# A change to a kernel

A Trainium2 kernel in raw Bass for eight cores. Each change is traced through the code before it is run; then its result is given, and at the end why.

## The inputs

From the reference program:

~~~python
D_MODEL = 1024
BATCH = 1
SEQ = 1024
DEPTH = 1
PLE_DIM = 256
EPS = 1e-6
RG_WIDTH = 512
RG_BLOCKS = 8
RG_BLOCK_DIM = RG_WIDTH // RG_BLOCKS
RG_CONV = 4
RG_C = 8.0
FOX_HEADS = 8
FOX_HEAD_DIM = 64
FOX_WIDTH = FOX_HEADS * FOX_HEAD_DIM
FOX_QBLOCK = 128
FOX_F_BIAS = 3.0
ML_HEADS = 4
ML_HEAD_DIM = 128
ML_WIDTH = ML_HEADS * ML_HEAD_DIM
ML_CHUNK = 128
ML_F_BIAS = 3.0
MIX_WIDTH = RG_WIDTH + FOX_WIDTH + ML_WIDTH
IN_SIZES = (RG_WIDTH, RG_WIDTH,
            FOX_WIDTH, FOX_WIDTH, FOX_WIDTH, FOX_HEADS, FOX_WIDTH,
            ML_WIDTH, ML_WIDTH, ML_WIDTH, ML_HEADS, ML_HEADS, ML_WIDTH, ML_WIDTH)
IN_WIDTH = sum(IN_SIZES)
kernel_name = "hybrid_rglru_fox_mlstm_parallel_heads"
_drawn_inputs = setup_inputs
def setup_inputs(seed: int = 0) -> dict:
    key = jax.random.key(seed)
    ks = jax.random.split(key, 20)
    def nrm(k, shape, scale):
        return scale * jax.random.normal(k, shape, jnp.float32)
    u = jax.random.uniform(ks[10], (DEPTH, RG_WIDTH), jnp.float32, minval=0.9, maxval=0.999)
    a0 = u ** (1.0 / RG_C)
    rg_lambda = jnp.log(a0) - jnp.log1p(-a0)
    return {
        "x": nrm(ks[0], (BATCH, SEQ, D_MODEL), 1.0),
        "p": nrm(ks[1], (DEPTH, BATCH, SEQ, PLE_DIM), 1.0),
        "norm_g": 1.0 + nrm(ks[2], (DEPTH, D_MODEL), 0.02),
        "w_in": nrm(ks[3], (DEPTH, D_MODEL, IN_WIDTH), D_MODEL ** -0.5),
        "rg_conv_w": nrm(ks[4], (DEPTH, RG_CONV, RG_WIDTH), RG_CONV ** -0.5),
        "rg_conv_b": nrm(ks[5], (DEPTH, RG_WIDTH), 0.01),
        "rg_wa": nrm(ks[6], (DEPTH, RG_BLOCKS, RG_BLOCK_DIM, RG_BLOCK_DIM), RG_BLOCK_DIM ** -0.5),
        "rg_ba": nrm(ks[7], (DEPTH, RG_WIDTH), 0.01),
        "rg_wx": nrm(ks[8], (DEPTH, RG_BLOCKS, RG_BLOCK_DIM, RG_BLOCK_DIM), RG_BLOCK_DIM ** -0.5),
        "rg_bx": nrm(ks[9], (DEPTH, RG_WIDTH), 0.01),
        "rg_lambda": rg_lambda,
        "fox_b_f": FOX_F_BIAS + nrm(ks[11], (DEPTH, FOX_HEADS), 0.5),
        "fox_q_g": 1.0 + nrm(ks[12], (DEPTH, FOX_HEAD_DIM), 0.02),
        "fox_k_g": 1.0 + nrm(ks[13], (DEPTH, FOX_HEAD_DIM), 0.02),
        "ml_b_i": nrm(ks[14], (DEPTH, ML_HEADS), 0.5),
        "ml_b_f": ML_F_BIAS + nrm(ks[15], (DEPTH, ML_HEADS), 0.5),
        "w_out": nrm(ks[16], (DEPTH, MIX_WIDTH, D_MODEL), (MIX_WIDTH ** -0.5) * ((2 * DEPTH) ** -0.5)),
        "ple_norm_g": 1.0 + nrm(ks[17], (DEPTH, D_MODEL), 0.02),
        "w_ple_gate": nrm(ks[18], (DEPTH, D_MODEL, D_MODEL), D_MODEL ** -0.5),
        "w_ple": nrm(ks[19], (DEPTH, PLE_DIM, D_MODEL), 0.5 * PLE_DIM ** -0.5),
    }
def setup_inputs(seed=0):
    import zlib
    import numpy as np
    out = dict(_drawn_inputs(seed))
    spreads = {}
    factors = {'rg_conv_b': 4.632,
     'rg_ba': 64.0,
     'rg_bx': 64.0,
     'fox_b_f': 25.064,
     'fox_q_g': 8.0,
     'fox_k_g': 8.0,
     'ml_b_f': 21.477,
     'ple_norm_g': 64.0}
    for name, (base, spread) in spreads.items():
        noise = np.random.default_rng([zlib.crc32(name.encode()), seed]).standard_normal(out[name].shape)
        drawn = base * np.exp(spread * noise) if base else spread * noise
        out[name] = __import__('jax').numpy.asarray(drawn.astype(out[name].dtype))
    for name, factor in factors.items():
        out[name] = (out[name] * factor).astype(out[name].dtype)
    return out
~~~

## The kernel

This version passes the check below. Parts that the changes do not touch are left out, as marked.

~~~python
from contextlib import ExitStack
import concourse.bass as bass
from concourse import mybir
ALU = mybir.AluOpType
ACT = mybir.ActivationFunctionType
AX_X = mybir.AxisListType.X
F32 = mybir.dt.float32
FR = mybir.dt.float32r
CORES = 8
P = 128
S = 1024
D = 1024
KD = D // P
HALF = 512
NB = S // P
OWN = NB - 1
OWN0 = OWN * P
# ... lines 18 to 20 left out
KB = 1024
# ... lines 22 to 24 left out
FOX_H, FOX_D = 8, 64
FOX_R = FOX_D + 1
ML_H = 4
CH = 128
CV = CH + 2
NG = 16
ALL_GROUPS = ("fox_v", "rg_x", "ml_a", "ml_b", "fox_k")
OWN_GROUPS = ("ml_q", "fox_q", "ml_o", "ml_gate", "rg_gate", "fox_gate")
RING, OWN_RING = 10, 4
N_MAIN = KD * len(ALL_GROUPS)
TAIL = [("in", 4, k) for k in range(4, KD)] + [("in", 5, k) for k in range(KD)]
TAIL += [("w_out", r, h) for r in (8, 9, 10, 11, 0, 1, 2, 3, 4, 5) for h in range(2)]
TAIL += [("w_out", r, h) for h in range(2) for r in (6, 7)]
N_TAIL = len(TAIL)
H_ORDER = [i // 2 + KD // 2 * (i % 2) for i in range(KD)]
GATE = [(r, h) for r in H_ORDER[:4] for h in range(2)] + [(r, h) for h in range(2) for r in H_ORDER[4:]]
EARLY, N_LATE = 2, 10
LATE = [("w_gate", r, h) for r, h in GATE[:N_LATE]]
LOW_POOL = (2, 4, 6, 8)
LOW_DVE = tuple(n for n in range(N_LATE) if n not in LOW_POOL)
TAIL += [("w_gate", r, h) for r, h in GATE[N_LATE:]]
T_GATE = N_MAIN + N_TAIL
N_GATE = len(TAIL) - N_TAIL
TAIL_LAST = {3: 1, KD + 3: 2}
SPLIT_AT = {0: (2,), 1: (3,), 3: (4,), 4: (5,), 7: (6, 7), 10: (8, 9), 11: (10, 11), 12: (12, 13), **{n - 1: (n,) for n in range(14, N_TAIL)}}
OWN_STEPS = [("in", g, k) for g in range(4) for k in range(KD)] + [("in", 4, k) for k in range(4)]
O_RG, O_PLE = 4 * KD, len(OWN_STEPS)
OWN_STEPS += [("ple", h, k) for h in range(2) for k in range(KP)]
BESIDE = [("own", O_RG + j) for j in range(4)] + [("tail", n) for n in range(N_TAIL)]
N_BESIDE = len(BESIDE) - 4
OWN_LAST = {KD * g + KD - 1: g + 1 for g in range(4)}
OWN_AT = {
    1: {1: 0, 3: 1, 5: 2, 7: 3, 11: 4, 14: 5, 17: 6, 20: 7},
    2: {7 + 3 * i: 8 + i for i in range(KD)},
# ... lines 59 to 67 stand in the diff
N_PRM = 58
G_BIAS, G_VALID, G_PAD, G_KEEP = 0, 16, 24, 32
G_Q, G_K = 96, 160
# ... lines 71 to 115 left out
def hybrid(nc, io):
    ctx = ExitStack()
    with ctx:
        BASE = 16512
        top = nc.sbuf_usable_end
        ctx.enter_context(nc.sbuf_tensor("arena", [P, (top - BASE - 96) // 4], F32))
# ... lines 122 to 127 left out
        def sem(name):
            return ctx.enter_context(nc.semaphore(name))
        xh = at("xh", [P, KD, S], FR, 0)
        xl = at("xl", [P, KD, S], FR, 32 * KB)
# ... lines 132 to 140 left out
        RK = o
# ... lines 142 to 147 left out
        keys = at("keys", [FOX_R, FOX_H, S], F32, RK)
# ... lines 149 to 153 left out
        RV = RK + 32 * KB
        xn = [at(f"xn{i}", [P, D], F32, RV + 4 * KB * i) for i in range(4)]
        vals = at("vals", [P, NB, HALF], F32, RV)
        yh = [at(f"yh{i}", [P, 4, P], FR, 4 * KB * i) for i in range(3)]
        yl = [at(f"yl{i}", [P, 4, P], FR, 32 * KB + 4 * KB * i) for i in range(3)]
        x_own = [at(f"x_own{h}", [P, HALF], F32, (20 + 4 * h) * KB) for h in range(2)]
        RB = RV + 16 * KB
        wg = at("wg", [P, KD, 96], FR, RB)
        wg_raw = at("wg_raw", [P, KD, NG], F32, RB + 3 * KB)
        gx = at("gx", [96, S], F32, RB + 4224)
        dg = at("dg", [P, NB, P], F32, RB + 8 * KB + 256)
        kn = [at(f"kn{i}", [P, FOX_H * FOX_D], F32, RB + 2112 * i) for i in range(2)]
        sq = at("sq", [P, HALF], F32, RB + 4224)
        tok = at("tok", [P, HALF], F32, RB + 4224 + 2 * KB)
        tokg = at("tokg", [P, HALF], F32, RB + 4224 + 4 * KB)
        probs = at("probs", [P, S], F32, RB)
        probsT = [[at(f"probsT{i}{r}", [P, 4, P], F32, o) for r, o in enumerate(places)]
                  for i, places in enumerate(((RB + 4 * KB, RB + 6 * KB), (56 * KB, 60 * KB)))]
        mg_t = at("mg_t", [P, HALF], F32, RB + 8 * KB)
        foxT = at("foxT", [P, 4, P], F32, RB + 8 * KB)
        fox_o = at("fox_o", [P, HALF], F32, RB + 10 * KB)
        ht = at("ht", [P, D], F32, RB + 4 * KB)
        th = at("th", [P, D], F32, RB + 8 * KB)
        o = RB + 12 * KB + 256
        cst = at("cst", [P, 4, P], F32, o)
        ident, mask, tri, ones = [cst[:, i, :] for i in range(4)]
# ... lines 180 to 192 left out
        fox_max = at("fox_max", [P, FOX_H], F32, o + 704)
        fox_den = at("fox_den", [P, FOX_H], F32, o + 736)
# ... lines 195 to 216 left out
        fox_g = at("fox_g", [P, HALF], F32, o)
# ... lines 218 to 225 left out
        ml_e = at("ml_e", [P, ML_H, CH], F32, o)
# ... lines 227 to 231 left out
        o += 6 * KB
        rstd_row = at("rstd_row", [P, S], F32, o)
        qT = at("qT", [P, FOX_H, P], F32, o)
# ... lines 235 to 242 stand in the diff
        l_prm, l_cst, l_wad, l_gc, l_wg, l_pT, l_xo, l_out, l_row = [sem(n) for n in (
            "params_loaded", "consts_loaded", "rg_weights_loaded", "gate_consts_loaded", "gate_weights_loaded", "p_loaded",
            "own_x_loaded", "out_saved", "keys_last_row_moved")]
# ... lines 246 to 252 left out
        s_ou, s_os, s_tu = sem("own_unit_done"), sem("own_chunk_used"), sem("tail_unit_done")
# ... lines 254 to 256 left out
        s_sc, s_pt, s_av = sem("scores_done"), sem("probs_transposed"), sem("fox_head_done")
        s_okt, s_osc, s_oin = sem("own_k_transposed"), sem("own_scores_done"), sem("own_part_done")
        s_st, s_ix, s_yt = sem("ml_state_added"), sem("ml_inter_done"), sem("y_transposed")
# ... lines 260 to 264 left out
        s_ci, s_ra, s_vs, s_ea = sem("rg_conv_begun"), sem("rg_act"), sem("values_saved"), sem("ml_exponents_done")
        s_sq, s_ka, s_qs, s_ot = sem("squares_done"), sem("keys_saved_act"), sem("qT_saved"), sem("own_gate_act")
        s_tr = sem("own_T_saved")
        s_ex, s_p1 = sem("probs_done"), sem("probsT_saved_act")
        s_mv, s_mc, s_kTs, s_ins = sem("ml_v_ready"), sem("ml_state_saved"), sem("own_kT_saved"), sem("own_part_saved")
        s_gTs = sem("fox_gateT_saved")
# ... lines 271 to 277 left out
        s_kq, s_kn, s_kd = sem("k_norm_steps"), sem("k_normalised"), sem("keys_saved_dve")
        s_og, s_vo = sem("own_gates"), sem("ones_set")
        s_mx, s_nm, s_p0 = sem("fox_max"), sem("fox_minus_max"), sem("probsT_saved_dve")
        s_mk, s_oe, s_md = sem("ml_k_ready"), sem("own_scores_weighted"), sem("ml_out_steps")
        s_fo, s_yl, s_pTl = sem("fox_out_steps"), sem("y_lo"), sem("pT_lo")
        s_h, s_hr, s_hl, s_fin = sem("h_ready"), sem("h_rstd_steps"), sem("hT_lo"), sem("final_steps")
        s_yr, s_qn = sem("y_rg_ready"), sem("q_normalised")
# ... lines 285 to 351 left out
        def _(g):
# ... lines 353 to 358 left out
            for j in range(len(OWN_STEPS)):
                i = j % OWN_RING
                g.wait_ge(l_own[i], 16 * (j // OWN_RING + 1))
                if j == O_PLE:
                    g.wait_ge(s_sc, 2)
# ... lines 364 to 370 left out
        def _(pe):
            mm = nc.tensor.matmul
            tp = nc.tensor.transpose
            def step(bank, st_h, st_l, mv_h, mv_l, first, last):
                mm(bank, st_h, mv_h, start=first, stop=False)
                mm(bank, st_h, mv_l, start=False, stop=False)
                return mm(bank, st_l, mv_h, start=False, stop=last)
            def half(h):
                return slice(h * HALF, (h + 1) * HALF)
# ... lines 380 to 395 left out
            def rstd_rows():
                pe.wait_ge(l_cst, 16)
                pe.wait_ge(s_dg, 1)
                for h, bank in enumerate((pT, pC)):
                    pe.wait_ge(s_vs, 4 + h)
                    mm(bank[:, :], ones, dg[:, 4 * h:4 * h + 4, :].rearrange("p b t -> p (b t)"), start=True, stop=True)\
                        .then_inc(s_rp, 1)
            def own(j):
                pe.wait_ge(s_osp, j + 1)
# ... lines 405 to 412 stand in the diff
                if kind == "own":
                    own(n)
                    return
                pe.wait_ge(s_msp, N_MAIN + n + 1)
                hi, lo = slot(("main", N_MAIN + n))
                name, a, b = TAIL[n]
# ... lines 419 to 428 stand in the diff
                        last.then_inc(s_wo, 1)
                        return
                last.then_inc(s_tu if n in TAIL_LAST else s_ts, 1)
            def ple_step(h, k):
# ... lines 433 to 439 stand in the diff
                last = step((pO, pV)[h][:, :], pT_h[:, k, :], pT_l[:, k, :], hi[:, :], lo[:, :], k == 0, k == KP - 1)
                if k == KP - 1:
                    last.then_inc(s_pl, 1)
            def rg_step(u, k):
# ... lines 444 to 447 left out
                if k == 0:
                    pe.wait_ge(*((s_vs, u + 1) if u < 2 else (s_zx, u - 1)))
                hi, lo = slot(("main", n))
# ... lines 451 to 456 left out
            def main(g, unit, k, b):
# ... lines 458 to 460 left out
                if k == 0:
# ... lines 462 to 469 left out
                    else:
                        pe.wait_ge(s_kn, unit - 1)
                ts = slice(b * P, (b + 1) * P)
                bank = FOX_K_BANK[unit] if g == 4 else pA[unit % 2]
# ... lines 474 to 479 left out
            def rg_gates(c, h):
                if c == 0 and h == 0:
                    pe.wait_ge(l_wad, 16)
                    pe.wait_ge(s_vs, NB)
# ... lines 484 to 504 left out
            def gate_sums():
# ... lines 506 to 510 left out
                mm(pV[:, 96:128], ones, logs[:, 64:96], start=True, stop=True).then_inc(s_gs, 1)
            def gate_maxima():
# ... lines 513 to 515 left out
                tp(pV[0:96, 384:512], col_c[:, :], ident).then_inc(s_gs, 1)
            def gate_spread():
# ... lines 518 to 521 left out
                mm(pV[:, 388:392], peak[0:ML_H, :], ident[0:ML_H, 0:ML_H], start=True, stop=True).then_inc(s_gb, 1)
            def q_transposes():
                pe.wait_ge(s_kn, 1)
# ... lines 525 to 534 left out
            def k_transposes(b):
                pe.wait_ge(s_kn, b + 2)
                if b < 2:
                    pe.wait_ge(s_ra, RA * (RG_T - 1) + 3 + b)
                else:
                    pe.wait_ge(s_ka, b - 1)
                    pe.wait_ge(s_kd, b - 1)
                for i in range(4):
                    at = b % 2 * HALF + i * P
                    last = tp(pS[:, at:at + P], kn[(b + 1) % 2][:, i * P:(i + 1) * P], ident)
                last.then_inc(s_kt, 1)
            def scores(h):
                if h == 0:
                    pe.wait_ge(s_ka, NB)
# ... lines 549 to 582 stand in the diff
                pe.wait_ge(s_mk, NB * q + 1)
                pe.wait_ge(*after)
                for i in range(2):
                    last = tp(pT[:, i * P:(i + 1) * P], kw[0][:, i, :], ident)
                last.then_inc(s_okt, 1)
            def own_scores(q, after):
                pe.wait_ge(s_kTs, q + 1)
                pe.wait_ge(*after)
                for i in range(2):
                    last = mm(pT[:, i * P:(i + 1) * P], own_kT[:, i, :], ml_qT[:, 2 * q + i, :], start=True, stop=True)
# ... lines 593 to 600 left out
            def state(q, b):
# ... lines 602 to 606 left out
                if b == 0 and q == 1:
                    pe.wait_ge(s_mc, 1)
# ... lines 609 to 611 left out
                for i in range(2):
                    last = mm(pC[:, i * CV:(i + 1) * CV], kw[unit % 2][:, i, :], vt[unit % 2][:, i, :], start=False,
                              stop=(b == OWN - 1 and i == 1))
                last.then_inc(s_st, 1)
            def inter(q, after):
                pe.wait_ge(s_mc, q + 1)
                pe.wait_ge(*after)
                for i in range(2):
                    last = mm(pT[:, i * CV:(i + 1) * CV], ml_qT[:, 2 * q + i, :], ml_c[:, i, :], start=True, stop=True)
# ... lines 621 to 640 stand in the diff
                    unit, k = divmod(i, KD)
                    for job in extra.get(i, ()):
                        job()
# ... lines 644 to 662 left out
            extra = {
# ... lines 664 to 676 left out
            extra = {
                3: [lambda: state(0, OWN - 1)],
                7: [lambda: inter(0, (s_qs, 2))],
                15: [lambda: own_k_transposes(1, (s_md, 2))],
# ... lines 681 to 683 left out
            for b in range(OWN - 1):
                extra.setdefault(KD * (b + 2) + 6, []).append(lambda b=b: state(1, b))
            phase(3, before, extra)
            extra = {KD * (b + 1) + 7: [lambda b=b: k_transposes(b)] for b in range(NB - 1)}
# ... lines 688 to 701 stand in the diff
                beside(i)
            def h_transposes(r):
                pe.wait_ge(s_h, r + 1)
                for i in range(4):
                    k = 4 * r + i
                    last = tp((pT, pC)[r][:, i * P:(i + 1) * P], ht[:, k * P:(k + 1) * P], ident)
# ... lines 708 to 714 left out
            for m, (k, h) in enumerate(GATE):
                n = H_ORDER.index(k)
                if m < N_LATE:
                    pe.wait_ge(*((s_lsp, LOW_POOL.index(m) + 1) if m in LOW_POOL else (s_lsd, LOW_DVE.index(m) + 1)))
                    hi, lo = slot(("late", m))
                else:
                    pe.wait_ge(s_msp, T_GATE + m - N_LATE + 1)
                    hi, lo = slot(("main", T_GATE + m - N_LATE))
# ... lines 723 to 727 left out
        def _(act):
            af = nc.scalar.activation
            def half(h):
                return slice(h * HALF, (h + 1) * HALF)
            act.dma_start(prm[:, :], io["prm"]).then_inc(l_prm, 16)
            nc.scalar.preload_act_table_set("natural_log_exp_and_others")
            def main_hi(*chunks):
                for n in chunks:
                    i = n % RING
                    act.wait_ge(l_main[i], 16 * (n // RING + 1))
                    af(main_h[i][:, :], main_raw[i][:, :], ACT.Copy).then_inc(s_mh, 1)
# ... lines 739 to 841 left out
            for h in range(ML_H):
                af(ml_e[:, h, :], ml_e[:, h, :], ACT.Exp, bias=lw[:, h, OWN:NB], scale=-1.0).then_inc(s_ea, 1)
# ... lines 844 to 847 left out
            af(tok[:, :], pO[:, :], ACT.Identity, scale=r_own).then_inc(s_ot, 1)
            def squares(bank, count, value, n):
# ... lines 850 to 852 left out
                af(sq[:, :], bank[:, :], ACT.Square).then_inc(s_sq, 1)
            def inverse_roots(n):
                rs = hs[:, 2 * (n % 2) + 1, :]
                act.wait_ge(s_kq, 2 * n + 2)
                if n > 1:
                    act.wait_ge(s_kn, n - 1)
                af(rs, hs[:, 2 * (n % 2), :], ACT.Ln).then_inc(s_kr, 1)
                act.wait_ge(s_kr, 2 * n + 1)
                af(rs, rs, ACT.Exp, scale=-0.5).then_inc(s_kr, 1)
            def gate_parts(done, bank, value, tanh):
                act.wait_ge(*done)
                af(value[:, :], bank[:, :], ACT.Identity, scale=r_own).then_inc(s_ot, 1)
                af(tanh[:, :], bank[:, :], ACT.Tanh, scale=half_r[:, OWN:OWN + 1]).then_inc(s_ot, 1)
            def queries_out():
                act.wait_ge(s_qt, 1)
                af(qT[0:FOX_D, 0:FOX_H:2, :], pT[0:FOX_D, :].rearrange("p (h t) -> p h t", t=P), ACT.Copy).then_inc(s_qs, 1)
            def keys_out(b):
# ... lines 870 to 872 left out
                af(keys[0:FOX_D, 0:FOX_H:2, b * P:(b + 1) * P],
                   pS[0:FOX_D, b % 2 * HALF:(b % 2 + 1) * HALF].rearrange("p (h t) -> p h t", t=P), ACT.Copy).then_inc(s_ka, 1)
            def ml_values(q, unit):
# ... lines 876 to 878 left out
                elif unit > 2 or q:
# ... lines 880 to 882 left out
                b = OWN if unit == 0 else unit - 1
                af(vt[unit % 2][:, :, 0:CH], pA[unit % 2][:, 2 * CH:].rearrange("p (h e) -> p h e", e=CH), ACT.Identity,
                   scale=rstd[:, b:b + 1]).then_inc(s_mv, 1)
# ... lines 886 to 901 stand in the diff
                af(own_kT[:, :, :].rearrange("p h t -> p (h t)"), pT[:, 0:2 * CH], ACT.Copy).then_inc(s_kTs, 1)
            def own_part_out(q):
                act.wait_ge(s_oin, q + 1)
                af(ml_n[:, 2 * q:2 * q + 2, :].rearrange("p h e -> p (h e)"), pT[:, 0:2 * CV], ACT.Copy).then_inc(s_ins, 1)
            def state_out(q):
# ... lines 907 to 909 left out
                af(ml_c[:, :, :].rearrange("p h e -> p (h e)"), pC[:, 0:2 * CV], ACT.Copy).then_inc(s_mc, 1)
            def y_out(wait, to, bank):
                act.wait_ge(*wait)
                af(to.rearrange("p e t -> p (e t)"), bank, ACT.Copy).then_inc(s_yh, 1)
            act.wait_ge(s_mqt, 1)
            af(ml_qT[:, :, :].rearrange("p h t -> p (h t)"), pT[:, :], ACT.Copy).then_inc(s_tr, 1)
# ... lines 916 to 951 left out
            for b in range(NB):
                if b == 6:
                    act.wait_ge(s_ou, 4)
                    af(mg_t[:, :], pO[:, :], ACT.Tanh, scale=half_r[:, OWN:OWN + 1]).then_inc(s_ot, 1)
# ... lines 956 to 960 left out
                if b == 2:
                    act.wait_ge(s_ou, 3)
                    af(ml_og[:, :], pO[:, :], ACT.Tanh, scale=half_r[:, OWN:OWN + 1]).then_inc(s_ot, 1)
                    nc.scalar.preload_act_table_set("natural_log_exp_and_others")
                if b == 4:
                    act.wait_ge(s_st, 2 * OWN)
                    act.dma_start(pT_raw[:, :, :], io["pT"].rearrange("(k q) t -> q k t", q=P)).then_inc(l_pT, 16)
                if b == 5:
                    act.wait_ge(l_pT, 16)
                    af(pT_h[:, :, :], pT_raw[:, :, :], ACT.Copy).then_inc(s_pTh, 1)
                    main_hi(N_MAIN, N_MAIN + 1)
            def late_hi(*chunks):
                for n in chunks:
# ... lines 974 to 980 stand in the diff
                if i in EARLY_AT:
                    late_hi(EARLY_AT[i])
                if i == 1:
                    keys_out(NB - 1)
# ... lines 985 to 1009 stand in the diff
            for n, k in enumerate(H_ORDER):
                act.wait_ge(s_ht, n % 2 + 1)
# ... lines 1012 to 1015 left out
                if n == 6:
                    act.wait_ge(s_h, 2)
                    af(th[:, :], ht[:, :], ACT.Square, accum_out=fin[:, 0:1]).then_inc(s_hq, 1)
# ... lines 1019 to 1025 left out
            af(fin[:, 3:4], fin[:, 2:3], ACT.Exp, scale=-0.5).then_inc(s_hs, 1)
            act.wait_ge(s_hs, 2)
            nc.scalar.preload_act_table_set("exp_and_others")
            for h in range(2):
                act.wait_ge(s_gp, h + 1)
                af(th[:, half(h)], pS[:, half(h)], ACT.Tanh, scale=fin[:, 3:4]).then_inc(s_th, 1)
        @block.vector
        def _(dve):
            v = nc.vector
            stt = v.scalar_tensor_tensor
            def half(h):
                return slice(h * HALF, (h + 1) * HALF)
# ... lines 1038 to 1043 left out
            def main_lo(*chunks):
                for n in chunks:
                    i = n % RING
                    dve.wait_ge(s_mh, n + 1)
                    v.tensor_tensor(main_l[i][:, :], main_raw[i][:, :], main_h[i][:, :], ALU.subtract).then_inc(s_msp, 1)
# ... lines 1049 to 1098 left out
            def rg_conv(c, h):
                dve.wait_ge(s_ci, 2 * c + 1 + h)
                for j in range(1, 4):
                    if j > 1:
                        dve.wait_ge(s_cv, 6 * c + 3 * h + j - 1)
                    lo, hi = (j, HALF) if h == 0 else (HALF, S)
# ... lines 1105 to 1232 left out
            def normalise(n, bank, eps):
                ss, rs = hs[:, 2 * (n % 2), :], hs[:, 2 * (n % 2) + 1, :]
                dve.wait_ge(s_sq, n + 1)
                v.tensor_reduce(ss, sq[:, :].rearrange("p (h d) -> p h d", d=FOX_D), AX_X, ALU.add).then_inc(s_kq, 1)
                dve.wait_ge(s_kq, 2 * n + 1)
                v.tensor_scalar(ss, ss, 1.0 / FOX_D, eps, ALU.mult, ALU.add).then_inc(s_kq, 1)
# ... lines 1239 to 1247 left out
                last.then_inc(s_kn, 1)
            def queries_out():
                dve.wait_ge(s_qt, 1)
                v.memset(qT[FOX_D:FOX_R, :, :], 1.0)
                v.tensor_copy(qT[0:FOX_D, 1:FOX_H:2, :], pT[FOX_D:, :].rearrange("p (h t) -> p h t", t=P)).then_inc(s_qs, 1)
            def ml_keys(q, unit):
                dve.wait_ge(s_mv, NB * q + unit + 1)
                to, bank = kw[unit % 2], pA[unit % 2]
# ... lines 1256 to 1265 left out
                for i in range(2):
                    w = col_kw[:, 2 * q + i, unit - 1:unit]
                    last = v.tensor_scalar(to[:, i, :], bank[:, i * CH:(i + 1) * CH], w, None, ALU.mult)
                last.then_inc(s_mk, 1)
            def keys_out(b):
                dve.wait_ge(s_kt, b + 1)
                v.tensor_copy(keys[0:FOX_D, 1:FOX_H:2, b * P:(b + 1) * P],
                              pS[FOX_D:, b % 2 * HALF:(b % 2 + 1) * HALF].rearrange("p (h t) -> p h t", t=P)).then_inc(s_kd, 1)
# ... lines 1274 to 1280 stand in the diff
                dve.wait_ge(s_pt, 2 * h + 1)
                if h > 1:
                    dve.wait_ge(s_av, h // 2)
                v.tensor_copy(probsT[h % 2][0][:, :, :].rearrange("p j t -> p (j t)"), pT[:, :]).then_inc(s_p0, 1)
            def weight_scores(q):
                dve.wait_ge(s_osc, q + 1)
                dve.wait_ge(s_ed, 1)
                v.tensor_tensor(own_kT[:, :, :], pT[:, 0:2 * P].rearrange("p (h t) -> p h t", t=P),
                                ml_e[:, 2 * q:2 * q + 2, :], ALU.mult).then_inc(s_oe, 1)
            def y_low(n, to, bank, high):
                dve.wait_ge(s_yh, n + 1)
                v.tensor_tensor(to.rearrange("p e t -> p (e t)"), bank, high.rearrange("p e t -> p (e t)"), ALU.subtract)\
                    .then_inc(s_yl, 1)
            def ml_sum(q):
                dve.wait_ge(s_ix, q + 1)
                dve.wait_ge(s_ins, q + 1)
                for i in range(2):
                    hh = 2 * q + i
                    stt(ml_n[:, hh, :], pT[:, i * CV:(i + 1) * CV], w_inter[:, hh:hh + 1], ml_n[:, hh, :], ALU.mult,
                        ALU.add).then_inc(s_md, 1)
            def ml_out(q):
                d = ml_den[:, 2 * q:2 * q + 2]
                n = ml_n[:, 2 * q:2 * q + 2, CH]
                dve.wait_ge(s_md, 4)
                stt(d, n, -1.0, n, ALU.mult, ALU.max).then_inc(s_md, 1)
                dve.wait_ge(s_md, 4 + 6 * q + 1)
                v.tensor_tensor(d, d, den_floor[:, 2 * q:2 * q + 2], ALU.max).then_inc(s_md, 1)
                dve.wait_ge(s_md, 4 + 6 * q + 2)
                v.reciprocal(d, d).then_inc(s_md, 1)
                dve.wait_ge(s_md, 4 + 6 * q + 3)
                v.tensor_scalar(d, d, quarter_r[:, OWN:OWN + 1], None, ALU.mult).then_inc(s_md, 1)
                dve.wait_ge(s_md, 4 + 6 * q + 4)
                dve.wait_ge(s_og, 2)
                for i in range(2):
                    hh = 2 * q + i
                    stt(ml_n[:, hh, 0:CH], ml_n[:, hh, 0:CH], ml_den[:, hh:hh + 1], ml_og[:, hh * CH:(hh + 1) * CH],
                        ALU.mult, ALU.mult).then_inc(s_md, 1)
# ... lines 1318 to 1350 left out
            for b in range(NB):
                if b == 6:
                    dve.wait_ge(s_ot, 3)
                    stt(mg_t[:, :], mg_t[:, :], 1.0, pO[:, :], ALU.add, ALU.mult).then_inc(s_og, 1)
                    dve.wait_ge(s_og, 1)
                    stt(ml_og[:, :], ml_og[:, :], 1.0, mg_t[:, :], ALU.add, ALU.mult).then_inc(s_og, 1)
# ... lines 1357 to 1365 left out
                if b == 6:
                    dve.wait_ge(s_pTh, 1)
                    v.tensor_tensor(pT_l[:, :, :], pT_raw[:, :, :], pT_h[:, :, :], ALU.subtract).then_inc(s_pTl, 1)
                    main_lo(N_MAIN, N_MAIN + 1)
            def fox_gate(r):
                heads, cols = slice(4 * r, 4 * r + 4), slice(2 * P * r, 2 * P * r + 2 * P)
                dve.wait_ge(s_ex, 4 * r + 4)
                v.reciprocal(fox_den[:, heads], fox_den[:, heads]).then_inc(s_fo, 1)
                dve.wait_ge(s_fo, 3 * r + 1)
                stt(fox_o[:, cols].rearrange("p (h d) -> p h d", d=FOX_D), fox_g[:, cols].rearrange("p (h d) -> p h d", d=FOX_D),
                    0.5, bc(fox_den[:, heads], FOX_D), ALU.mult, ALU.mult).then_inc(s_fo, 1)
            def fox_out(r):
# ... lines 1378 to 1384 stand in the diff
                    dve.wait_ge(s_lh, n + 1)
                    v.tensor_tensor(late_l[n][:, :], late_raw[n][:, :], late_h[n][:, :], ALU.subtract).then_inc(s_lsd, 1)
            for i in range(N_BESIDE):
# ... lines 1388 to 1417 stand in the diff
                if i in EARLY_AT:
                    late_lo(EARLY_AT[i])
                if i == 35:
                    late_lo(3, 5)
            dve.wait_ge(l_xo, 32)
            for h in range(2):
                dve.wait_ge(s_wo, h + 1)
                v.tensor_tensor(ht[:, half(h)], pA[h][:, :], x_own[h][:, :], ALU.add).then_inc(s_h, 1)
            for n, k in enumerate(H_ORDER):
# ... lines 1427 to 1436 left out
            for h in range(2):
                dve.wait_ge(s_th, h + 1)
                stt(th[:, half(h)], th[:, half(h)], 1.0, (pO, pV)[h][:, :], ALU.add, ALU.mult).then_inc(s_fin, 1)
                dve.wait_ge(s_fin, 2 * h + 1)
                stt(ht[:, half(h)], th[:, half(h)], 0.5, ht[:, half(h)], ALU.mult, ALU.add).then_inc(s_fin, 1)
# ... lines 1442 to 1489 left out
        before = np.zeros((P, NB), f32)
# ... lines 1491 to 1503 left out
~~~

## The check

Each version is built for the chip and then run in the instruction-level simulator with its race detector on. The run must end, and the outputs must be finite and agree with the reference within bounds. A version can fail by a data race, a semaphore race, a deadlock, NaN or inf, wrong values, a read of memory that it has not written, or a refusal by the build. The simulator fills memory that was never written with NaN and refuses most reads of bytes that still belong to an earlier tile.

## Change 1, to the kernel above

~~~diff
--- before.py
+++ after.py
@@ -59,9 +59,10 @@
     3: {},
     4: {**{1 + 3 * i: 16 + i for i in range(KD)}, **{31 + 2 * i: 24 + i for i in range(KD)}},
 }
-SCORES_AT = (7, 10, 12, 15, 17, 20, 22, 25)
-PT_AT = (*SCORES_AT[1:], 28)
-AV_AT = (*(i + 1 for i in SCORES_AT[2::2]), 30)
+PT0_AT = (11, 14, 16, 19, 21, 24, 26, 28)
+PT1_AT = (13, 15, 18, 20, 23, 25, 27, 29)
+SCORES_AT = (7, 9, *PT1_AT[:-2])
+AV_AT = tuple(i + 2 for i in PT1_AT[1::2])
 EARLY_AT = {14: 0, 17: 1}
 LATE_AT = {31: (2,), 32: (3,), 33: (4,), 35: (5,)}
 C_NG, C_PG, C_CW, C_CB, C_BA, C_BX, C_LAM, C_TINY, C_EPS, C_VP = 0, 8, 16, 32, 36, 40, 44, 48, 49, 50
@@ -235,8 +236,10 @@
         hT_l = at("hT_l", [P, KD, P], FR, o)
         ml_n = at("ml_n", [P, ML_H, CV], F32, o + 4 * KB)
         pS = ctx.enter_context(nc.psum_tensor("pS", [P, 2 * HALF], F32))
-        pA0, pA1, pO, pT, pC, pV = [ctx.enter_context(nc.psum_tensor(n, [P, HALF], F32))
-                                    for n in ("pA0", "pA1", "pO", "pT", "pC", "pV")]
+        pA0, pA1, pO, pT = [ctx.enter_context(nc.psum_tensor(n, [P, HALF], F32)) for n in ("pA0", "pA1", "pO", "pT")]
+        pCV = ctx.enter_context(nc.psum_tensor("pCV", [P, 2 * HALF], F32))
+        pC, pV = pCV[:, 0:HALF], pCV[:, HALF:]
+        S_BANKS = [pS, pCV]
         pA = [pA0, pA1]
         FOX_K_BANK = [(pA0, pA1, pV)[b % 3] for b in range(NB)]
         V_BANK = [pA0[:, :], pA1[:, :], pO[:, :], pT[:, :], pC[:, :], pV[:, :], pS[:, 0:HALF], pS[:, HALF:]]
@@ -405,8 +408,8 @@
                 hi, lo = slot(("own", j))
                 _, a, b = OWN_STEPS[j]
                 if b == 0:
-                    pe.wait_ge(*((s_vs, 3), (s_ot, 1), (s_kn, 1), (s_ot, 2), (s_og, 1))[a])
-                last = step(pO[:, :], xh[:, b, OWN0:], xl[:, b, OWN0:], hi[:, :], lo[:, :], b == 0, b == KD - 1)
+                    pe.wait_ge(*((s_vs, 3), (s_ot, 1), (s_kn, 1), (s_ot, 2), (s_kn, NB))[a])
+                last = step((pA0 if a == 4 else pO)[:, :], xh[:, b, OWN0:], xl[:, b, OWN0:], hi[:, :], lo[:, :], b == 0, b == KD - 1)
                 last.then_inc(s_ou if j in OWN_LAST else s_os, 1)
             def beside(i):
                 kind, n = BESIDE[i]
@@ -419,10 +422,10 @@
                 if name == "in":
                     if a == 5 and b == 0:
                         pe.wait_ge(s_kn, NB + 1)
-                    last = step((pO, pA1)[a - 4][:, :], xh[:, b, OWN0:], xl[:, b, OWN0:], hi[:, :], lo[:, :], b == 0, b == KD - 1)
+                    last = step((pA0, pA1)[a - 4][:, :], xh[:, b, OWN0:], xl[:, b, OWN0:], hi[:, :], lo[:, :], b == 0, b == KD - 1)
                 else:
                     if a == 8:
-                        pe.wait_ge(*((s_kn, NB + 1), (s_ot, 7))[b])
+                        pe.wait_ge(*((s_yr, 1), (s_ot, 7))[b])
                     pe.wait_ge(s_yl, 1 if a >= 8 else 2 if a < 4 else 3 if a < 6 else 4)
                     last = step(pA[b][:, :], yh[a // 4][:, a % 4, :], yl[a // 4][:, a % 4, :], hi[:, :], lo[:, :], a == 8, a == 7)
                     if a == 7:
@@ -433,7 +436,7 @@
                 j = O_PLE + KP * h + k
                 pe.wait_ge(s_osp, j + 1)
                 if k == 0:
-                    pe.wait_ge(*((s_fo, 6), (s_gTs, 2))[h])
+                    pe.wait_ge(*((s_fo, 6), (s_ex, FOX_H))[h])
                 if h == 0 and k == 0:
                     pe.wait_ge(s_pTl, 1)
                 hi, lo = slot(("own", j))
@@ -549,34 +552,39 @@
                     pe.wait_ge(s_kd, NB)
                     pe.wait_ge(s_qs, 2)
                     pe.wait_ge(l_row, 16)
+                elif h == 1:
+                    pe.wait_ge(s_mc, 2)
                 else:
-                    pe.wait_ge(s_ex, h)
-                mm(pS[:, half(0)], qT[0:FOX_R, h, :], keys[:, h, half(0)], start=True, stop=True)
-                mm(pS[:, half(1)], qT[0:FOX_R, h, :], keys[:, h, half(1)], start=True, stop=False)
-                mm(pS[:, OWN0:], ident, mask, start=False, stop=True).then_inc(s_sc, 1)
+                    pe.wait_ge(s_ex, h - 1)
+                bank = S_BANKS[h % 2]
+                mm(bank[:, half(0)], qT[0:FOX_R, h, :], keys[:, h, half(0)], start=True, stop=True)
+                mm(bank[:, half(1)], qT[0:FOX_R, h, :], keys[:, h, half(1)], start=True, stop=False)
+                mm(bank[:, OWN0:], ident, mask, start=False, stop=True).then_inc(s_sc, 1)
             def probs_transposes(h, r):
-                pe.wait_ge(s_ex, h + 1)
                 if r == 0:
-                    pe.wait_ge(*((s_p0, h) if h else (s_md, 4)))
+                    pe.wait_ge(s_ex, h + 1)
+                    pe.wait_ge(*((s_p1, h) if h else (s_yl, 1)))
+                    if h == 4:
+                        pe.wait_ge(s_gTs, 1)
                 else:
-                    pe.wait_ge(*((s_p1, h) if h else (s_mc, 2)))
+                    pe.wait_ge(s_p0, h + 1)
                 for i in range(4):
                     j = 4 * r + i
-                    last = tp((pT, pC)[r][:, i * P:(i + 1) * P], probs[:, j * P:(j + 1) * P], ident)
+                    last = tp(pT[:, i * P:(i + 1) * P], probs[:, j * P:(j + 1) * P], ident)
                 last.then_inc(s_pt, 1)
             def fox_pair(p):
                 pe.wait_ge(s_p0, 2 * p + 2)
                 pe.wait_ge(s_p1, 2 * p + 2)
                 if p == 0:
                     pe.wait_ge(s_vs, NB)
-                    pe.wait_ge(s_yl, 1)
+                    pe.wait_ge(s_og, 1)
                 if p == 2:
-                    pe.wait_ge(s_gTs, 1)
-                bank, at = (pV, pO)[p // 2], slice(p * P, (p + 1) * P)
+                    pe.wait_ge(s_fo, 3)
+                at = slice(p * P, (p + 1) * P)
                 for j in range(NB):
                     for i in range(2):
                         cols = slice((2 * p + i) * FOX_D, (2 * p + i + 1) * FOX_D)
-                        last = mm(bank[i * FOX_D:(i + 1) * FOX_D, at], vals[:, j, cols], probsT[i][j // 4][:, j % 4, :],
+                        last = mm(pO[i * FOX_D:(i + 1) * FOX_D, at], vals[:, j, cols], probsT[i][j // 4][:, j % 4, :],
                                   start=(j == 0), stop=(j == NB - 1))
                 last.then_inc(s_av, 1)
             def own_k_transposes(q, after):
@@ -621,20 +629,19 @@
                 last.then_inc(s_ix, 1)
             def ml_y_transposes():
                 pe.wait_ge(s_md, 2 * MD)
-                pe.wait_ge(s_kn, NB + 1)
                 for i in range(ML_H):
-                    last = tp(pV[:, i * P:(i + 1) * P], ml_n[:, i, 0:CH], ident)
+                    last = tp(pT[:, i * P:(i + 1) * P], ml_n[:, i, 0:CH], ident)
                 last.then_inc(s_yt, 1)
             def rg_gate_transposes():
                 pe.wait_ge(s_og, 3)
                 for i in range(4):
-                    last = tp(pO[:, i * P:(i + 1) * P], mg_t[:, i * P:(i + 1) * P], ident)
+                    last = tp(pA0[:, i * P:(i + 1) * P], mg_t[:, i * P:(i + 1) * P], ident)
                 last.then_inc(s_rgt, 1)
             def fox_gate_transposes(r):
                 pe.wait_ge(s_fo, 3 * r + 2)
-                pe.wait_ge(*((s_yr, 1), (s_fo, 3))[r])
-                for i in (2 * r, 2 * r + 1):
-                    last = tp((pO, pV)[r][:, i * P:(i + 1) * P], fox_o[:, i * P:(i + 1) * P], ident)
+                pe.wait_ge(*((s_p1, 4), (s_ex, 7))[r])
+                for i in range(2):
+                    last = tp((pT, pS)[r][:, i * P:(i + 1) * P], fox_o[:, (2 * r + i) * P:(2 * r + i + 1) * P], ident)
                 last.then_inc(s_yt, 1)
             def phase(g, blocks, extra):
                 for i in range(NB * KD):
@@ -688,14 +695,15 @@
             extra[3] = [lambda: state(1, OWN - 1)]
             extra[7] = [lambda: inter(1, (s_ins, 2))]
             phase(4, range(NB), extra)
-            extra = {6: [lambda: ml_y_transposes()], 5: [lambda: k_transposes(NB - 1)], 15: [lambda: rg_gate_transposes()],
-                     20: [lambda: fox_gate_transposes(0)], 29: [lambda: fox_gate_transposes(1)]}
+            extra = {6: [lambda: ml_y_transposes()], 5: [lambda: k_transposes(NB - 1)], 12: [lambda: rg_gate_transposes()]}
             for h in range(FOX_H):
+                extra.setdefault(PT0_AT[h], []).append(lambda h=h: probs_transposes(h, 0))
+                extra.setdefault(PT1_AT[h], []).append(lambda h=h: probs_transposes(h, 1))
                 extra.setdefault(SCORES_AT[h], []).append(lambda h=h: scores(h))
-                extra.setdefault(PT_AT[h], []).append(lambda h=h: probs_transposes(h, 0))
-                extra.setdefault(PT_AT[h], []).append(lambda h=h: probs_transposes(h, 1))
-                if h % 2:
-                    extra.setdefault(AV_AT[h // 2], []).append(lambda p=h // 2: fox_pair(p))
+            for p, i in enumerate(AV_AT):
+                extra.setdefault(i, []).append(lambda p=p: fox_pair(p))
+            for r, h in enumerate((3, 6)):
+                extra.setdefault(PT1_AT[h] + r, []).append(lambda r=r: fox_gate_transposes(r))
             for i in range(len(BESIDE)):
                 for job in extra.get(i, ()):
                     job()
@@ -886,16 +894,16 @@
             def probabilities(h):
                 act.wait_ge(s_nm, h + 1)
                 act.wait_ge(*((s_pt, 2 * h) if h else (s_kt, NB)))
-                af(probs[:, :], pS[:, :], ACT.Exp, bias=fox_max[:, h:h + 1], accum_out=fox_den[:, h:h + 1])\
+                af(probs[:, :], S_BANKS[h % 2][:, :], ACT.Exp, bias=fox_max[:, h:h + 1], accum_out=fox_den[:, h:h + 1])\
                     .then_inc(s_ex, 1)
             def probs_out(h):
                 act.wait_ge(s_pt, 2 * h + 2)
                 if h > 1:
                     act.wait_ge(s_av, h // 2)
-                af(probsT[h % 2][1][:, :, :].rearrange("p j t -> p (j t)"), pC[:, :], ACT.Copy).then_inc(s_p1, 1)
+                af(probsT[h % 2][1][:, :, :].rearrange("p j t -> p (j t)"), pT[:, :], ACT.Copy).then_inc(s_p1, 1)
             def fox_gate_out(r):
                 act.wait_ge(s_yt, r + 2)
-                af(foxT[:, 2 * r:2 * r + 2, :].rearrange("p e t -> p (e t)"), (pO, pV)[r][:, 2 * P * r:2 * P * (r + 1)], ACT.Copy)\
+                af(foxT[:, 2 * r:2 * r + 2, :].rearrange("p e t -> p (e t)"), (pT, pS)[r][:, 0:2 * P], ACT.Copy)\
                     .then_inc(s_gTs, 1)
             def own_keys_out(q):
                 act.wait_ge(s_okt, q + 1)
@@ -974,7 +982,7 @@
                     act.wait_ge(l_late[n], 16)
                     af(late_h[n][:, :], late_raw[n][:, :], ACT.Copy).then_inc(s_lh, 1)
             for i in range(N_BESIDE):
-                if i in (23, 31):
+                if i in (24, 31):
                     r = i // 31
                     y_out((s_fo, 3 * r + 3), yh[1][:, 2 * r:2 * r + 2, :], fox_g[:, 2 * P * r:2 * P * (r + 1)])
                 main_hi(*(N_MAIN + n for n in SPLIT_AT.get(i, ())))
@@ -985,25 +993,26 @@
                 if i == 2:
                     nc.scalar.preload_act_table_set("exp_and_others")
                 if i == 7:
-                    y_out((s_yt, 1), yh[2][:, :, :], pV[:, :])
+                    y_out((s_yt, 1), yh[2][:, :, :], pT[:, :])
+                    probabilities(0)
                 for h in range(FOX_H):
-                    if i == PT_AT[h]:
+                    if i == PT1_AT[h]:
                         probs_out(h)
-                    if i == SCORES_AT[h]:
-                        probabilities(h)
-                if i == 11:
+                        if h < FOX_H - 1:
+                            probabilities(h + 1)
+                if i in (PT1_AT[3], PT1_AT[6] + 1):
+                    fox_gate_out(i // (PT1_AT[3] + 1))
+                if i == 9:
                     act.wait_ge(s_og, 2)
-                    gate_parts((s_tu, 1), pO, mg_t, fox_o)
+                    gate_parts((s_tu, 1), pA0, mg_t, fox_o)
                 if i == 16:
                     act.wait_ge(s_og, 3)
                     gate_parts((s_tu, 2), pA1, fox_g, fox_o)
-                if i == 18:
+                if i == 15:
                     y_out((s_yr, 1), yh[0][:, :, :], y_rg[:, :, :].rearrange("p e t -> p (e t)"))
                 if i == 21:
                     for h in range(2):
                         act.dma_start(x_own[h][:, :], io["x"][OWN, :, half(h)]).then_inc(l_xo, 16)
-                if i in (21, 29):
-                    fox_gate_out(i // 29)
                 late_hi(*LATE_AT.get(i, ()))
             nc.scalar.preload_act_table_set("natural_log_exp_and_others")
             late_hi(6, 7)
@@ -1274,7 +1283,7 @@
             def maxima(h):
                 m = fox_max[:, h:h + 1]
                 dve.wait_ge(s_sc, h + 1)
-                v.tensor_reduce(m, pS[:, :], AX_X, ALU.max).then_inc(s_mx, 1)
+                v.tensor_reduce(m, S_BANKS[h % 2][:, :], AX_X, ALU.max).then_inc(s_mx, 1)
                 dve.wait_ge(s_mx, h + 1)
                 v.tensor_scalar(m, m, -1.0, None, ALU.mult).then_inc(s_nm, 1)
             def probs_out(h):
@@ -1378,7 +1387,7 @@
                 cols = slice(2 * P * r, 2 * P * r + 2 * P)
                 dve.wait_ge(s_av, 2 * r + 2)
                 dve.wait_ge(s_gTs, r + 1)
-                v.tensor_tensor(fox_g[:, cols], (pV, pO)[r][:, cols], foxT[:, 2 * r:2 * r + 2, :].rearrange("p e t -> p (e t)"),
+                v.tensor_tensor(fox_g[:, cols], pO[:, cols], foxT[:, 2 * r:2 * r + 2, :].rearrange("p e t -> p (e t)"),
                                 ALU.mult).then_inc(s_fo, 1)
             def late_lo(*chunks):
                 for n in chunks:
@@ -1388,30 +1397,30 @@
                 if i == 1:
                     keys_out(NB - 1)
                 for h in range(FOX_H):
-                    if i == PT_AT[h]:
+                    if i == PT0_AT[h]:
                         probs_out(h)
                     if i == SCORES_AT[h]:
                         maxima(h)
                 if i == 8:
-                    y_low(0, yl[2][:, :, :], pV[:, :], yh[2][:, :, :])
-                if i == 12:
+                    y_low(0, yl[2][:, :, :], pT[:, :], yh[2][:, :, :])
+                if i == 10:
                     dve.wait_ge(s_ot, 5)
                     stt(mg_t[:, :], fox_o[:, :], 1.0, mg_t[:, :], ALU.add, ALU.mult).then_inc(s_og, 1)
-                if i == 16:
+                if i == 13:
                     y_flat = y_rg[:, :, :].rearrange("p c t -> p (c t)")
                     dve.wait_ge(s_rgt, 1)
-                    stt(y_flat, y_flat, 0.5, pO[:, :], ALU.mult, ALU.mult).then_inc(s_yr, 1)
+                    stt(y_flat, y_flat, 0.5, pA0[:, :], ALU.mult, ALU.mult).then_inc(s_yr, 1)
                 if i == 18:
                     dve.wait_ge(s_ot, 7)
                     stt(fox_g[:, :], fox_o[:, :], 1.0, fox_g[:, :], ALU.add, ALU.mult).then_inc(s_og, 1)
-                if i == 19:
+                if i == 16:
                     y_low(1, yl[0][:, :, :], y_rg[:, :, :].rearrange("p e t -> p (e t)"), yh[0][:, :, :])
                 if i in (19, 28):
                     dve.wait_ge(s_og, 4)
                     fox_gate(i // 28)
-                if i in (22, 31):
+                if i in (23, 31):
                     fox_out(i // 31)
-                if i in (24, 31):
+                if i in (25, 31):
                     r = i // 31
                     y_low(2 + r, yl[1][:, 2 * r:2 * r + 2, :], fox_g[:, 2 * P * r:2 * P * (r + 1)], yh[1][:, 2 * r:2 * r + 2, :])
                 main_lo(*(N_MAIN + n for n in SPLIT_AT.get(i, ())))
~~~

### Trace

1. The hunks, in the diff's order.
   - Index tables: `PT0_AT`, `PT1_AT`, `SCORES_AT` and `AV_AT` replace `SCORES_AT`, `PT_AT` and `AV_AT`.
   - PSUM: pC and pV become halves of a two-bank pCV; `S_BANKS = [pS, pCV]`.
   - `own`/`beside`: group 4 moves from pO to pA0, with new waits on s_kn and s_yr; the second `ple_step` half waits s_ex 8.
   - `scores` alternates banks; `probs_transposes` uses pT for both halves; `fox_pair` writes only pO.
   - `ml_y_transposes` goes to pT, `rg_gate_transposes` to pA0, `fox_gate_transposes` to pT and pS.
   - The PE job list is rebuilt.
   - ACT: `probabilities`, `probs_out`, `fox_gate_out` and loop indices follow.
   - DVE: `maxima`, `fox_out` and loop indices follow.

2. Table values. `SCORES_AT = (7, 9, *PT1_AT[:-2])` gives (7, 9, 13, 15, 18, 20, 23, 25). `PT1_AT[1::2]` is (15, 20, 25, 29), so `AV_AT` is (17, 22, 27, 31). All arrays of eight have eight entries and all keys lie below `len(BESIDE)`, which is 4 + 36 = 40; N_BESIDE is 36.

3. PSUM space and slicing. pS takes two banks, pA0, pA1, pO and pT four, pCV two: eight banks, which is all there is. pC and pV are now slices and are sliced again. `ident` is made by slicing `cst` and is itself sliced in `ident[0:ML_H, 0:ML_H]`, so a nested slice is in use already. Each score matmul still writes at most 512 columns in one bank. Closed.

4. Is pA0 free when own group 4 starts? `FOX_K_BANK` gives blocks 0, 3 and 6 to pA0. Query normalisation is s_kn 1 and block b is s_kn b + 2, so block 6 is s_kn 8. The new wait `(s_kn, NB)` is 8. After the group, ACT reads pA0 in `gate_parts((s_tu, 1), pA0, ...)`, giving s_ot 4 and 5. DVE waits s_ot 5 and gives s_og 3, on which `rg_gate_transposes` waits. DVE reads the result and gives s_yr 1, on which w_out row 8 waits. Closed by those lines.

5. Is pO free for `fox_pair(0)`? Its last earlier reader is the DVE `stt(mg_t..., pO...)` giving s_og 1, and ACT's tanh came before it through s_ot 3. `pe.wait_ge(s_og, 1)` closes it. Pair 2 waits s_fo 3, after `fox_out(0)` has read columns 0 to 255, so that read cannot collide with PE in the bank. Pair 1 follows pair 0 on PE with no reader between.

6. pCV for scores. At h = 1 the wait `s_mc, 2` frees pC. pV held key blocks 2 and 5, and `k_transposes(7)`, earlier on PE, waits s_kn 9. For h ≥ 2, `s_ex, h - 1` means head h − 2's exponential has read the bank, and that exponential waits s_nm, after the maxima read it. Closed.

7. pT sharing. `ml_y_transposes` waits s_md 2·MD, past both `ml_sum` reads. `PT0(0)` waits s_yl 1, after ACT's and DVE's reads. Then `PT0(h)` waits s_p1 h and `PT1(h)` waits `s_p0, h + 1`, the DVE copy of the first half. `fox_gate_transposes(0)` waits s_p1 4 and `PT0(4)` waits s_gTs 1. No unordered reuse appears. This does add a dependency: PE's `PT1(h)` now needs DVE's `probs_out(h)` finished. That copy has its own wait, `if h > 1: dve.wait_ge(s_av, h // 2)`.

8. Could that new wait close a cycle with `fox_pair`? `fox_pair(p)` gives s_av its value p + 1. The chain is PE `PT1(h)` → DVE `probs_out(h)` → s_av h // 2 → PE `fox_pair(h // 2 - 1)`. So `fox_pair(h // 2 - 1)` must be issued on PE before `PT1(h)`.
   - h = 2: needs pair 0. Pair 0 is at 17, `PT1(2)` at 18. Satisfied.
   - h = 3: s_av 1 again. Satisfied.
   - h = 4: needs pair 1. Pair 1 is at 22, `PT1(4)` at 23. Satisfied.
   - h = 5: s_av 2 again. Satisfied.
   - h = 6: needs pair 2. Pair 2 is at 27, and `PT1_AT[6]` is also 27. The order within the list decides.

9. The list at key 27. The initial dictionary has keys 5, 6 and 12 only. The loop `for h in range(FOX_H)` runs first and appends `probs_transposes(6, 1)` at 27 (no `PT0_AT` or `SCORES_AT` entry is 27). Only afterwards does `for p, i in enumerate(AV_AT)` append `fox_pair(2)`. The jobs run as `for job in extra.get(i, ()): job()`, so PE issues `PT1(6)` first and `fox_pair(2)` second.

10. Values at that point.
   - PE 26 issued `PT0(6)`, making s_pt 13. PE 27 begins with `pe.wait_ge(s_p0, 7)`.
   - s_p0 is 6 after heads 0 to 5. The seventh increment comes only from DVE's `probs_out(6)` at i = 26.
   - DVE passes `s_pt, 13` and stops at `dve.wait_ge(s_av, 3)`.
   - s_av is 2 after pairs 0 and 1. Its third increment is on the last matmul of `fox_pair(2)`, behind PE's stalled wait.
   Could ACT help? At i = 27 its `probs_out(6)` waits s_pt 14, which `PT1(6)` would give; ACT raises neither s_p0 nor s_av. The cycle has no exit.

11. Is there an earlier stall? Main trips:
   - PE 14 `PT0(1)` needs s_ex 2 and s_p1 1, both from ACT 13, which needs s_pt 2 from PE 13.
   - DVE 16 waits s_av 1 from PE 17; before it PE 16 needs s_yr 1 (DVE 13) and chunk 12 (DVE 12).
   - PE 20's gate transpose needs s_fo 2 from DVE 19 and s_p1 4 from ACT 20, which is met by s_pt 8 just before.
   - DVE 21 waits s_av 2 from PE 22, whose s_p0 4 came at DVE 19.
   - ACT 24 waits s_fo 3 from DVE 23.
   - PE 26 `PT0(6)` needs s_ex 7 and s_p1 6 from ACT 25.
   All are met, so execution reaches key 27.

12. Remaining places. `fox_gate_transposes(1)` on pS waits s_ex 7, head 6 being the last on pS. `i // (PT1_AT[3] + 1)` is 20 // 21 = 0 and 28 // 21 = 1, the intended r. s_yh increments at ACT 7, 15, 24 and 31 match `y_low` 0 to 3. foxT overlays mg_t, but `rg_gate_transposes` reads mg_t on PE before the gate transpose that foxT's writer awaits.

13. Weighing: the bank moves are guarded by the printed waits. The fault is the order at index 27: PE waits for DVE's copy of head 6, and that copy waits for `fox_pair(2)` queued behind PE's own wait. It holds on every schedule, and no earlier fault was found. The forecast is a deadlock.

Verdict before the run: it deadlocks (chance of passing: 3 in 100).

### Result

The version deadlocked.

~~~text
DeadlockException: Deadlock detected!
simulate(): machine quiescent with 20 timeline(s) still parked — deadlock:
  core 0 I-2471: parked on SemWait { wait: SyncWait { sync_type: semaphore, id: 240, ant_name: Some("probsT_saved_dve"), wait_mode: sem_ge_imm, wait_value: Some(7), wait_reg: None }, receive_overhead_ns: 29 }
  core 0 I-3315: parked on SemWait { wait: SyncWait { sync_type: semaphore, id: 173, ant_name: Some("probs_transposed"), wait_mode: sem_ge_imm, wait_value: Some(14), wait_reg: None }, receive_overhead_ns: 4 }
  core 0 I-4128: parked on SemWait { wait: SyncWait { sync_type: semaphore, id: 174, ant_name: Some("fox_head_done"), wait_mode: sem_ge_imm, wait_value: Some(3), wait_reg: None }, receive_overhead_ns: 7 }
[cut]
~~~

## Trying a fix

Steps 8 to 10 found this fault: I-2471, I-3315 and I-4128 wait for probsT_saved_dve 7, probs_transposed 14 and fox_head_done 3. The other parked timelines are cut. `fox_pair(2)` must precede `probs_transposes(6, 1)` at key 27; registering pairs first supplies that without changing a table.

~~~diff
--- before.py
+++ after.py
@@ -697,10 +697,10 @@
             phase(4, range(NB), extra)
             extra = {6: [lambda: ml_y_transposes()], 5: [lambda: k_transposes(NB - 1)], 12: [lambda: rg_gate_transposes()]}
+            for p, i in enumerate(AV_AT):
+                extra.setdefault(i, []).append(lambda p=p: fox_pair(p))
             for h in range(FOX_H):
                 extra.setdefault(PT0_AT[h], []).append(lambda h=h: probs_transposes(h, 0))
                 extra.setdefault(PT1_AT[h], []).append(lambda h=h: probs_transposes(h, 1))
                 extra.setdefault(SCORES_AT[h], []).append(lambda h=h: scores(h))
-            for p, i in enumerate(AV_AT):
-                extra.setdefault(i, []).append(lambda p=p: fox_pair(p))
             for r, h in enumerate((3, 6)):
                 extra.setdefault(PT1_AT[h] + r, []).append(lambda r=r: fox_gate_transposes(r))
~~~

Pair 2 needs s_p0 6, s_p1 6 and s_fo 3, all raised by DVE and ACT before index 26, so s_av 3 arrives and DVE can copy head 6. Keys 17, 22 and 31 hold no other printed job, so nothing else moves. The later waits (s_ex 8, s_p0 8, s_gTs 2, s_av 4, s_fo 6) also have reachable producers. The remaining risk is a race or stall in left-out lines that the deadlock hid; the printed order makes a pass likely. Chance of passing: 88 in 100.

The patched version passed the check.

The run confirms that issuing `fox_pair(2)` first at index 27 ends the deadlock, and that the outputs stay in bounds with no race reported; the patched version was not run on a chip. It cures the fault and keeps every hunk's aim. At that index head 6's second-half transposes now follow pair 2; ACT's copy of them already waited for that pair through `act.wait_ge(s_av, h // 2)`. The bank moves passed only together, so no run proves one of them alone.

## Why change 1 failed

A wait must not depend on work queued behind it on the same engine. The rule comes from the code: each engine runs its jobs in the order in which they are issued. In the first kernel the same DVE wait was harmless: pair 2 stood at 23, head 6's transposes at 25, and the second half went to pC without waiting for that head's DVE copy. A chip would hang too, as the Trainium skill's page "Debugging Trainium Hangs" says of unsatisfiable waits (not run).

The trace in hindsight. Steps 8 to 10 decided it, and they hold. The first message also bears on step 11's question of an earlier stall, since the run reached head 6. Step 7 rested on the left-out value of `MD` for "past both `ml_sum` reads". The failing run left the bank-sharing conclusions of steps 4 to 7 and 12 open; the patched version keeps those lines and passed, which agrees with them as a whole. The trace named no second fault, and the passing run showed none.

To carry over. When a change makes one half of a job wait for the other half's copy, follow the copy's own buffer-reuse wait back to its producer. Where both jobs share a schedule index, read the order in which the lists append them.
